# A change to a kernel

A Trainium2 kernel in raw Bass. Each change is traced through the code before it is run; then its result is given, and at the end why.

## The inputs

From the reference program:

~~~python
D_MODEL = 1024
BATCH = 1
SEQ = 128
DEPTH = 2
DEC_BATCH = 1
DEC_SEQ = 256
PAST_LEN = 128
GRID_W = 64
N_EVEN = (DEPTH + 1) // 2
N_ODD = DEPTH // 2
D_A = D_MODEL // 2
D_B = D_MODEL // 2
B_GROUPS = 4
CHUNK = 128
D_EVEN_IN = 3 * D_A + 2 * D_B
D_C = D_MODEL // 4
C_GROUPS = 4
C_GW = D_C // C_GROUPS
N_HEADS = 12
QK_NOPE = 64
QK_ROPE = 32
V_DIM = 64
Q_LORA = 384
KV_LORA = 256
D_ODD_IN = D_C + Q_LORA + KV_LORA + QK_ROPE
ROPE_BASE = 10000.0
Q_BLOCK = 128
N_GROUPS_MOE = 4
EXPERTS_PER_GROUP = 4
N_EXPERTS = N_GROUPS_MOE * EXPERTS_PER_GROUP
TOP_K = 2
D_EXPERT = 256
EPS = 1e-6
MOD_SCALE = 0.5
kernel_name = "hybrid_diffusion_prefix_step"
~~~

The reference program's inputs, by name, type and shape:

~~~text
x_prompt: float32 [1, 128, 1024]
x_sample: float32 [1, 256, 1024]
cache_ckv: float32 [1, 1, 128, 256]
cache_kpe: float32 [1, 1, 128, 32]
c: float32 [1, 1024]
c_ctx: float32 [1024]
mod_w: float32 [2, 1024, 6144]
mod_b: float32 [2, 6144]
norm1_g: float32 [2, 1024]
norm2_g: float32 [2, 1024]
ev_w_in: float32 [1, 1024, 2560]
ev_conv_w: float32 [1, 3, 512]
ev_sgu_norm_g: float32 [1, 512]
ev_sgu_w: float32 [1, 4, 128, 128]
ev_sgu_b: float32 [1, 4, 128]
ev_w_out: float32 [1, 1024, 1024]
od_w_in: float32 [1, 1024, 928]
od_q_norm_g: float32 [1, 384]
od_w_uq: float32 [1, 384, 1152]
od_kv_norm_g: float32 [1, 256]
od_w_ukv: float32 [1, 256, 1536]
od_w_out: float32 [1, 1024, 1024]
moe_wg: float32 [2, 1024, 4]
moe_bg: float32 [2, 4]
moe_we: float32 [2, 1024, 4, 4]
moe_be: float32 [2, 4, 4]
moe_w1: float32 [2, 16, 1024, 256]
moe_w3: float32 [2, 16, 1024, 256]
moe_w2: float32 [2, 16, 256, 1024]
final_norm_g: float32 [1024]
~~~

## The kernel

This version passes the check below. Parts that the changes do not touch are left out, as marked.

~~~python
from contextlib import ExitStack
import concourse.bass as bass
from concourse import mybir
F32 = mybir.dt.float32
I32 = mybir.dt.int32
ALU = mybir.AluOpType
ACT = mybir.ActivationFunctionType
AX = mybir.AxisListType.X
P = 128
D = 1024
DC = D // P
TILES = 3
T = TILES * P
GRID_W = 64
EPS = 1e-6
NH, NOPE, ROPE, VD = 12, 64, 32, 64
QH = NOPE + ROPE
QL, KVL, DCF = 384, 256, 256
Z_Q, Z_KV, Z_PE, Z_END = DCF, DCF + QL, DCF + QL + KVL, DCF + QL + KVL + ROPE
NE, NG, EPG, DE = 16, 4, 4, 256
SLOT = 2048
NSLOT = 12
HALF = P // 2
PAIRS = NE // 2
UNROLL = 2
TURNS = PAIRS // UNROLL
STEPS = PAIRS + (2 * T - PAIRS) // HALF + 1
T_CUM, T_ALL, T_ROUNDS, T_END = 0, 8, 9, 17
SCALE = float(QH) ** -0.5
# ... lines 30 to 36 stand in the diff
            ev_w_in, ev_conv_w, ev_sgu_norm_g, ev_sgu_w, ev_sgu_b, ev_w_out, od_w_in, od_q_norm_g,
            od_w_uq, od_kv_norm_g, od_w_ukv, od_w_out, moe_wg, moe_bg, moe_we, moe_be, moe_w1,
            moe_w3, moe_w2, final_norm_g, consts, y_prompt, y_sample, new_ckv, new_kpe):
    with ExitStack() as ctx:
# ... lines 41 to 43 left out
        def S(name):
            if name not in sems:
                sems[name] = ctx.enter_context(nc.semaphore(name))
            return sems[name]
        TIMES = dict(mod_mm=1, mod_row=1, mod_cmm=1, mod_col=1, norm_root=3, norm_xn=3, norm_tr=3, norm_hT_act=3,
                     norm_hT_dve=3, gate_rows=4, gate_rows_mm=4, out_mm=6, x1=3, x2=3, router_mm=1,
                     gdiff=1, gexp=1, ediff=1, eexp=1, h_tr=3, h_act=3, h_dve=3, mask=1, rank_mm=1, table=1, onehot=1,
                     meta_mm=1, meta=1, y_sum=3)
        def L(k, name, n):
            return S(name), TIMES[name] * k + n
        RING = NSLOT * SLOT
        pool = sb("pool", [P, RING + 8112])
        SCR = RING
        x = sb("x", [P, TILES, D])
        hT = sb("hT", [P, DC, T])
        xn = sb("xn", [P, TILES, D])
        yT = sb("yT", [P, DC, T])
        mrow = [sb(f"mrow{l}", [P, 3, 512]) for l in range(2)]
        ga = sb("ga", [P, 2, D])
        cst = sb("cst", [P, C_END])
# ... lines 64 to 80 left out
        ps = ctx.enter_context(nc.psum_tensor("ps", [P, 8, 512], F32))
        ident = cst[:, C_ID:C_ID + P]
        def scratch(at, n, base=SCR):
            assert base + at + n <= RING + 8112
            return pool[:, base + at:base + at + n]
# ... lines 86 to 93 left out
        OB = SCR - SLOT
        q = scratch(0, TILES * NH * QH, OB).rearrange("p (t n) -> p t n", t=3)
        z = scratch(3456, 3 * Z_END, OB).rearrange("p (t n) -> p t n", t=3)
        o = scratch(3456, 3 * NH * VD, OB).rearrange("p (t n) -> p t n", t=3)
        qT = scratch(6240, 2 * T, OB).rearrange("p (b n) -> p b n", b=2)
        kT = scratch(7008, 1024, OB).rearrange("p (b n) -> p b n", b=2)
        pr_s = scratch(8032, 896, OB)
        prT = scratch(8928, 896, OB)
        rtmp = scratch(8032, 768, OB).rearrange("p (k n) -> p k n", k=4)
# ... lines 103 to 111 stand in the diff
        fmid = [hT[:, :, :].rearrange("p a b -> p (a b)")[:, 2304:3072].rearrange("p (k n) -> p k n", k=2), qT]
        vv = xn[:, :, :].rearrange("p a b -> p (a b)").rearrange("p (t n) -> p t n", t=4)
        select = scratch(0, TILES * P).rearrange("p (t n) -> p t n", t=TILES)
        other = scratch(TILES * P, TILES * P).rearrange("p (t n) -> p t n", t=TILES)
        hTe = scratch(D, D)
        ys = scratch(2 * D, D)
        sil = scratch(3072, DE)
        hid = scratch(3328, DE)
        hidT = scratch(3584, DE).rearrange("p (c n) -> p c n", c=2)
        condraw = scratch(5900, 2 * DC).rearrange("p (r c) -> p r c", r=2)
        rt = scratch(3840, 1800)
# ... lines 123 to 146 stand in the diff
            s0 = cursor[0] if cursor[0] + n <= limit else 0
            cursor[0] = s0 + n
# ... lines 149 to 163 left out
        def expert_places(l, order):
            waits, before = [owner.get(s) for s in range(NSLOT)], list(count)
# ... lines 166 to 169 left out
            return waits, before, order
# ... lines 171 to 174 left out
        for name, at, used in (("v", 2048, ("v_mm", 3)), ("gate_c", 512, ("conv_mm", 4)), ("xa", 1024, ("conv_mm", 4)),
                               ("gate_b", 0, ("conv_mm", 4)), ("u", 1536, ("sgu_mm", 4))):
# ... lines 177 to 204 left out
            def link(self, ins):
                self.n += 1
                ins.then_inc(self.sem, 1)
                self.eng.wait_ge(self.sem, self.n if self.turn is None else self.turn * self.per + self.n)
# ... lines 209 to 216 left out
        def bank2(b, n):
            return ps[:, b:b + 2, :].rearrange("p b n -> p (b n)")[:, 0:n]
# ... lines 219 to 225 stand in the diff
        def _(sp):
            def steps_until(l, entry):
                return sp.value_load(table[0:1, l, entry], min_val=1, max_val=STEPS)
# ... lines 229 to 241 left out
            def expert_load(l, k, e, u):
                s, w = 3 * u + k, (moe_w1, moe_w3, moe_w2)[k]
                sp.dma_start(pool[:, s * SLOT:(s + 1) * SLOT],
                             w[l, bass.ds(e, 1)].rearrange("a (p c) n -> p (a c n)", p=P)).then_inc(S(f"slot{s}"), 16)
# ... lines 246 to 267 left out
            def biases():
                sp.wait_ge(S("rows_zero"), 2)
                for l in range(2):
                    for r in range(2):
                        for j in range(4):
                            sp.dma_start(mrow[l][32 * j + r:32 * j + r + 1, :, :],
                                         mod_b[l].rearrange("(i j n) -> j i n", i=3, j=4)[j:j + 1]).then_inc(S("bias"), 16)
# ... lines 275 to 303 left out
        def _(gps):
            for l in range(2):
                nc.gpsimd.memset(mrow[l][:, :, :], 0.0).then_inc(S("rows_zero"), 1)
# ... lines 307 to 314 left out
            def rows_out(l):
                row_of = idx[:, :]
                gps.wait_ge(*L(l, "meta", 1))
# ... lines 318 to 320 left out
                with gps.Fori(2, n + 2) as j:
                    gps.wait_ge(S(f"L{l}_ys"), j)
                    gps.nop()
                    nc.gpsimd.tensor_copy(idx_now[:, :], row_of[:, bass.ds(j, 1)]).then_inc(S(f"L{l}_idx_now"), 1)
                    gps.wait_ge(*L(l, "meta", 1))
# ... lines 326 to 329 left out
            def row_sums(l):
                for t in range(TILES):
                    gps.wait_ge(S(f"y_rows{t}"), 32 * (l + 1))
                    a, b = (yg[k][:, t * D:(t + 1) * D] for k in range(2))
                    nc.gpsimd.tensor_tensor(a, a, b, ALU.add).then_inc(S("y_sum"), 1)
# ... lines 335 to 354 left out
        def _(act):
            a_ = nc.scalar
            ch = Chain(act, "act_chain")
            def row(src, n):
                return src.rearrange("(a n) -> a n", a=1).broadcast_to((P, n))
# ... lines 360 to 368 left out
            def squares(name, ready, dst, src, out):
                act.wait_ge(S(ready[0]), ready[1])
                a_.activation(dst, src, ACT.Square, accum_out=out).then_inc(S(name + "_ss"), 1)
# ... lines 372 to 374 left out
            def norm_evacuate(l, w):
                scale, shift = norm_columns(l, w)
                act.wait_ge(S(f"norm_cols{2 * l + w}"), 1)
                for t in range(TILES):
                    act.wait_ge(*L(2 * l + w, "norm_tr", t + 1))
                    for cc in range(HT_ACT):
                        ins = a_.activation(hT[:, cc, t * P:(t + 1) * P], bank2(2 * t, D)[:, cc * P:(cc + 1) * P],
                                            ACT.Identity, bias=shift(cc, cond_of(t)), scale=scale(cc, cond_of(t)))
                    ins.then_inc(S("norm_hT_act"), 1)
            def router_exps(l):
                act.wait_ge(*L(l, "gdiff", 1))
                a_.activation(R["gexp"], R["gdiff"], ACT.Exp).then_inc(S("gexp"), 1)
                act.wait_ge(*L(l, "ediff", 1))
# ... lines 388 to 409 stand in the diff
                            .then_inc(S(f"y_rows{t}"), 16)
# ... lines 411 to 417 stand in the diff
            a_.activation(cs32[:, :, 0:2], condraw[:, :, :].rearrange("p r c -> p c r"), ACT.Silu).then_inc(S("cs32"), 1)
            norm_squares("early", 16 * N_EARLY)
# ... lines 420 to 422 left out
            for j in range(4):
# ... lines 424 to 426 left out
                a_.activation(gcs, ps[:, (3, 6)[j % 2], 0:T], ACT.Copy).then_inc(S("gate_c"), 1)
            act.wait_ge(S("sgu_tr"), 1)
            a_.activation(sguT, ps[:, 1, :].rearrange("p (g n) -> p g n", g=4), ACT.Copy).then_inc(S("sguT"), 1)
# ... lines 430 to 438 stand in the diff
            for t in range(TILES):
                act.wait_ge(S("z_mm"), 2 * t + 2)
                ch.link(a_.activation(z[:, t, 512:Z_END], ps[:, 2 * t + 1, 0:Z_END - 512], ACT.Copy))
# ... lines 442 to 447 left out
            for cc in range(3):
                act.wait_ge(S("qn_tr"), cc + 1)
                a_.activation(qnT[:, cc, :], ps[:, cc, 0:T], ACT.Copy, scale=qg[:, cc:cc + 1]).then_inc(S("qnT"), 1)
            for t in range(TILES):
                act.wait_ge(S("q_mm"), t + 1)
                for n, w in ((0, 512), (1, 512), (2, 128)):
                    ins = a_.activation(q[:, t, n * 512:n * 512 + w], ps[:, 3 * (t % 2) + n, 0:w], ACT.Copy)
                ins.then_inc(S("q_out"), 1)
            def k_pair(g):
                act.wait_ge(S("k_mm"), g + 1)
                for b in range(2):
                    ins = a_.activation(kT[0:NOPE, b, :], ps[b * NOPE:(b + 1) * NOPE, 0, :], ACT.Copy)
                ins.then_inc(S("kT"), 1)
            k_pair(0)
# ... lines 462 to 481 stand in the diff
                act.wait_ge(S("y"), t + 1)
                act.dma_start(y_prompt[0] if t == 0 else y_sample[0, (t - 1) * P:t * P, :], xn[:, t, :]) \
# ... lines 484 to 487 left out
        def _(dve):
            v_ = nc.vector
# ... lines 490 to 499 stand in the diff
                if i != 1:
                    w, v = ((0, 1), None, (1, 0))[i]
                    v_.scalar_tensor_tensor(scg[l][:, w], modcol[l][:, i, :, v, :], 1.0,
                                            gcol[:, l, w, :].unsqueeze(2).broadcast_to((P, DC, 2)), ALU.add, ALU.mult) \
                        .then_inc(S(f"norm_cols{2 * l + w}"), 1)
# ... lines 505 to 508 left out
            def norm_evacuate(l, w):
                scale, shift = norm_columns(l, w)
# ... lines 511 to 517 left out
            def project_out(l):
                dve.wait_ge(*L(2 * l + 0, "gate_rows", 4))
                for t in range(TILES):
                    for n in range(2):
                        dve.wait_ge(*L(l, "out_mm", 2 * t + n + 1))
                        link(v_.tensor_tensor(xn[:, t, n * 512:n * 512 + 512], ps[:, 2 * t + n, :],
                                              ga[:, cond_of(t), n * 512:n * 512 + 512], ALU.mult))
                    v_.tensor_tensor(x[:, t, :], x[:, t, :], xn[:, t, :], ALU.add).then_inc(S("x1"), 1)
            def first_of(dst, values, top):
                b = (P, TILES, 4)
                link(v_.tensor_tensor(R["cand"], values, top.broadcast_to(b), ALU.is_equal))
                link(v_.tensor_tensor(R["cand"], R["cand"], first.broadcast_to(b), ALU.mult))
                link(v_.tensor_reduce(R["cmax"], R["cand"], AX, ALU.max))
                link(v_.tensor_tensor(dst, R["cand"], R["cmax"].broadcast_to(b), ALU.is_equal))
# ... lines 532 to 538 stand in the diff
                v_.tensor_tensor(R["gdiff"], glog, R["gmax"].broadcast_to(b), ALU.subtract).then_inc(S("gdiff"), 1)
                first_of(R["ghot"], glog, R["gmax"])
                link(v_.tensor_tensor(R["esel4"], elog, R["ghot"].unsqueeze(3).broadcast_to(b44), ALU.mult))
                link(v_.tensor_reduce(R["esel"], R["esel4"].rearrange("p t g e -> p t e g"), AX, ALU.add))
                link(v_.tensor_reduce(R["top1"], R["esel"], AX, ALU.max))
                first_of(R["hot1"], R["esel"], R["top1"])
                link(v_.scalar_tensor_tensor(R["rest"], R["hot1"], NEG, R["esel"], ALU.mult, ALU.add))
                link(v_.tensor_reduce(R["top2"], R["rest"], AX, ALU.max))
# ... lines 547 to 556 left out
            def place_tokens(l):
                b44, b2n = (P, TILES, 4, 4), (P, TILES, 2, NE)
                for k, name in enumerate(("hot1", "hot2")):
                    link(v_.tensor_tensor(hot[:, :, k].rearrange("p t (g e) -> p t g e", g=NG),
                                          R["ghot"].unsqueeze(3).broadcast_to(b44), R[name].unsqueeze(2).broadcast_to(b44), ALU.mult))
# ... lines 562 to 571 stand in the diff
                link(v_.tensor_tensor(s1, s3, rounds, ALU.subtract))
# ... lines 573 to 579 stand in the diff
                for e in range(2):
                    link(v_.tensor_tensor(prod.rearrange("p t k (q e) -> p t k q e", e=2)[:, :, :, :, e].rearrange("p t k q -> p (t k) q"),
# ... lines 582 to 590 stand in the diff
                link(v_.tensor_tensor(place_hot, cst[:, C_IOTA:C_IOTA + P].unsqueeze(1).unsqueeze(1).broadcast_to((P, TILES, 2, P)),
                                      R["place"].unsqueeze(3).broadcast_to((P, TILES, 2, P)), ALU.is_equal))
                bs, bs1 = (P, TILES, 2, STEPS), (P, TILES, 2, STEPS + 1)
                steps_hot = R["steps_hot"].rearrange("p t (k n) -> p t k n", k=2)
                rhs = R["steps_rhs"].rearrange("p t (v k n) -> p t v k n", v=2, k=2)
                link(v_.tensor_tensor(steps_hot, cst[:, C_IOTA:C_IOTA + STEPS + 1].unsqueeze(1).unsqueeze(1).broadcast_to(bs1),
                                      R["step"].unsqueeze(3).broadcast_to(bs1), ALU.is_equal))
                steps_now = steps_hot[:, :, :, 0:STEPS]
                numbers = cst[:, C_TOK:C_HALF].rearrange("p (t k) -> p t k", k=2)
# ... lines 600 to 609 stand in the diff
            def experts(l):
                steps_hot = R["steps_hot"].rearrange("p t (k n) -> p t k n", k=2)
                def select_tokens(at, ready):
                    for k in range(2):
                        out = (select, other)[k]
                        ins = v_.tensor_tensor(out, place_hot[:, :, k, :], steps_hot[:, :, k, at].broadcast_to((P, TILES, P)), ALU.mult)
                    ins.then_inc(S(f"L{l}_select_parts"), 1)
# ... lines 617 to 638 stand in the diff
                    dve.wait_ge(*L(l, "y_sum", t + 1))
                    a = yg[0][:, t * D:(t + 1) * D]
                    link(v_.tensor_tensor(a, a, ga[:, cond_of(t), :], ALU.mult))
                    v_.tensor_tensor(x[:, t, :], x[:, t, :], a, ALU.add).then_inc(S("x2"), 1)
            dve.wait_ge(S("early"), 16 * N_EARLY)
            normalise(0)
            mod_round(0, 0)
# ... lines 646 to 650 left out
            for j in range(4):
# ... lines 652 to 663 left out
                v_.tensor_tensor(yT[:, j, :], cv, ps[:, b2, 0:T], ALU.mult).then_inc(S("y_conv"), 1)
            for g in range(4):
                dve.wait_ge(S("sgu_mm"), g + 1)
                link(v_.scalar_tensor_tensor(sv.rearrange("p (t n) -> p t n", t=TILES),
                                             ps[:, (1, 4)[g % 2], 0:T].rearrange("p (t n) -> p t n", t=TILES),
                                             sgug[:, g:g + 1], sgub[:, g, :].unsqueeze(1).broadcast_to((P, TILES, P)),
                                             ALU.mult, ALU.add))
                link(v_.tensor_tensor(yT[:, 4 + g, :], sv, ps[:, (2, 3)[g % 2], 0:T], ALU.mult))
                dve.sem_inc(S("y_sgu"), 1)
            mod_round(0, 1)
            project_out(0)
            mod_round(0, 2)
            normalise(1)
# ... lines 677 to 683 stand in the diff
            normalise(2)
            norm_evacuate(1, 0)
# ... lines 686 to 734 left out
            for t in (1, 2):
                dve.wait_ge(S("q_out"), t + 1)
                qpe = q[:, t, :].rearrange("p (h n) -> p h n", h=NH)[:, :, NOPE:QH].rearrange("p h (k a n) -> p h k a n", k=2, a=2)
                for k in range(2):
# ... lines 739 to 747 left out
                    link(v_.tensor_tensor(two, tmp[2], tmp[3], ALU.add))
            dve.sem_inc(S("q_rot"), 1)
            for kt in range(4):
                dve.wait_ge(S("v2_mm"), kt + 1)
                v_.tensor_copy(vv[:, kt, :], bank2((6, 3)[kt % 2], NH * VD)).then_inc(S("vv"), 1)
            def head_probs_out(h):
# ... lines 754 to 780 stand in the diff
            head_out(NH - 1)
            for t in range(TILES):
# ... lines 783 to 792 left out
            dve.wait_ge(S("finalg"), 16)
# ... lines 794 to 798 left out
        def _(pe):
            mm, tr = nc.tensor.matmul, nc.tensor.transpose
            def mod_round(l, i):
                mod_rows(l, i)
                mod_columns(l, i)
            def mod_rows(l, i):
                for j in range(4):
                    arrived(pe, f"mod{l}.{4 * i + j}")
                w = [weight(f"mod{l}.{4 * i + j}", DC, 512) for j in range(4)]
                for cc in range(DC):
                    for j in range(4):
                        ins = mm(ps[32 * j:32 * j + 32, 7, :], cs32[:, cc, :], w[j][:, cc, :], start=cc == 0, stop=cc == DC - 1)
                ins.then_inc(S("mod_mm"), 1)
            def mod_columns(l, i):
                pe.wait_ge(*L(3 * l + i, "mod_row", 1))
                pick = ident.rearrange("p (v h a) -> p h v a", v=2, h=2)
                for cc in range(DC):
                    for h in range(2):
                        ins = mm(ps[64 * h:64 * h + 64, 6, 4 * cc:4 * cc + 4], mrow[l][:, i, cc::DC], pick[:, h, :, 0:2],
                                 start=True, stop=True)
                ins.then_inc(S("mod_cmm"), 1)
            def norm_transposes(l, w):
                for t in range(TILES):
                    pe.wait_ge(*L(2 * l + w, "norm_xn", t + 1))
                    for cc in range(DC):
                        ins = tr(bank2(2 * t, D)[:, cc * P:(cc + 1) * P], xn[:, t, cc::DC], ident)
                    ins.then_inc(S("norm_tr"), 1)
# ... lines 826 to 839 stand in the diff
                    for n in range(2):
                        for k in range(DC):
                            ins = mm(ps[:, 2 * t + n, :], yT[:, k, t * P:(t + 1) * P],
                                     weight(parts[k // 4], 4, D)[:, k % 4, n * 512:n * 512 + 512], start=k == 0, stop=k == DC - 1)
                        ins.then_inc(S("out_mm"), 1)
            def router(l):
                for t in range(TILES):
# ... lines 847 to 884 stand in the diff
                    w2 = [pool[:, (3 * (2 * u + e) + 2) * SLOT:3 * (2 * u + e + 1) * SLOT]
# ... lines 886 to 902 stand in the diff
                        for cc in range(2):
                            for e, m in enumerate(halves):
# ... lines 905 to 913 stand in the diff
                            pe.wait_ge(S(f"slot{s}"), i * 16 + 16 * (before[s] + 1))
                        pe.nop()
                        so_far = pe.value_load(table[0:1, l, bass.ds(i * UNROLL + (T_CUM + u), 1)], min_val=0, max_val=STEPS)
                        rounds = pe.value_load(table[0:1, l, bass.ds(i * UNROLL + (T_ROUNDS + u), 1)], min_val=1, max_val=T // HALF)
                        with pe.Fori(0, rounds) as r:
                            step(so_far + r, u)
                n = pe.value_load(table[0:1, l, T_ALL:T_ALL + 1], min_val=PAIRS, max_val=STEPS)
# ... lines 921 to 965 left out
            mod_round(0, 1)
            pe.wait_ge(*L(1, "mod_col", 1))
            gate_rows(0, 0)
            arrived(pe, "out0.0")
            arrived(pe, "out0.1")
            project_out(0, ("out0.0", "out0.1"))
            pe.wait_ge(*L(0, "gate_rows", 4))
# ... lines 973 to 985 stand in the diff
            norm_transposes(1, 0)
            wait_hT(1, 0)
            for half in range(2):
                arrived(pe, f"in1.{half}")
                w = weight(f"in1.{half}", 4, Z_END)
# ... lines 991 to 999 left out
            pe.wait_ge(*L(1, "gate_rows", 4))
# ... lines 1001 to 1057 left out
            def head_probs(h):
                pe.wait_ge(S("probs"), h + 1)
                for m in range(7):
                    ins = tr(bank2(4, 7 * P)[:, m * P:(m + 1) * P], pr_s[:, m * P:(m + 1) * P], ident)
                ins.then_inc(S("p_tr"), 1)
# ... lines 1063 to 1104 stand in the diff
            for t in range(TILES):
                for k in range(6):
                    ins = tr(bank2(2 * t, 6 * P)[:, k * P:(k + 1) * P], o[:, t, k * P:(k + 1) * P], ident)
                ins.then_inc(S("o_tr"), 1)
            pe.wait_ge(*L(4, "mod_col", 1))
            gate_rows(1, 0)
            pe.wait_ge(S("y_att"), 3)
            arrived(pe, "out1.0")
            arrived(pe, "out1.1")
# ... lines 1114 to 1123 stand in the diff
    import numpy as np
    out = np.zeros((P, C_END), np.float64)
    out[:, C_ID:C_ID + P] = np.eye(P)
    p = np.arange(P)
    gw = DCF // 4
    for at, n, tiles in ((C_CS1, P, 1), (C_CS2, 2 * P, 2)):
        for k in range(tiles):
            ang = 2 * np.pi * ((np.outer(p + k * P, np.arange(n))) % n) / n
            scale = 1.0 / np.sqrt(n * gw)
# ... lines 1133 to 1140 left out
    for t in range(2):
        tok = t * P + p
        for k, pos in enumerate((tok // GRID_W, tok % GRID_W)):
            ang = (pos.astype(np.float32)[:, None] * inv[None, :]).astype(np.float32)
            out[:, C_COS + 16 * t + 8 * k:C_COS + 16 * t + 8 * k + 8] = np.cos(ang)
            out[:, C_SIN + 16 * t + 8 * k:C_SIN + 16 * t + 8 * k + 8] = np.sin(ang)
    out[:, C_FIRST:C_TRI] = np.arange(4, 0, -1)
    out[:, C_TRI:C_IOTA] = p[:, None] < p[None, :]
    out[:, C_IOTA:C_TOK] = p
    for t in range(TILES):
# ... lines 1151 to 1156 stand in the diff
       "od_w_uq", "od_kv_norm_g", "od_w_ukv", "od_w_out", "moe_wg", "moe_bg", "moe_we", "moe_be", "moe_w1",
       "moe_w3", "moe_w2", "final_norm_g"]
OUTS = [(1, P, D), (1, 2 * P, D), (1, 1, P, KVL), (1, 1, P, ROPE)]
def kernel(**inputs):
    import numpy as np
# ... lines 1162 to 1176 left out
~~~

## The check

Each version is built for the chip and then run in the instruction-level simulator with its race detector on. The run must end, and the outputs must be finite and agree with the reference within bounds. A version can fail by a data race, a semaphore race, a deadlock, NaN or inf, wrong values, a read of memory that it has not written, or a refusal by the build. The simulator fills memory that was never written with NaN and refuses most reads of bytes that still belong to an earlier tile. The race detector takes semaphore waits and drains, with what follows from them, as order. Queue order serves between TensorE's matmuls and transposes, except in the row-tile case below; on another engine it does not order a compute instruction's write after an earlier compute instruction's read, whatever the distance. It also counts as data races, when nothing orders them, two engines on one PSUM bank and 32-partition quadrant, reads included; two matmuls from different row tiles of one tiling mode into one bank and quadrant; and two Pool instructions in which different Q7 cores both read or both write the same 16 partitions, the cores being counted from each operand's start partition. A wait on an engine's compute instruction covers its earlier compute instructions. Most reads of SBUF or PSUM bytes last written under another tensor's name are refused, padding included.

## Change 1, to the kernel above

~~~diff
--- before.py
+++ after.py
@@ -30,7 +30,7 @@
 NEG = -3.0e38
 FAR = 65536.0
 C_ID, C_CS1, C_CS2, C_CC, C_COS, C_SIN, C_FIRST = 0, 128, 384, 1408, 1664, 1696, 1728
-C_TRI, C_IOTA, C_TOK, C_HALF, C_ONE, C_END = 1732, 1860, 1988, 1994, 2010, 2011
+C_TRI, C_IOTA, C_TOK, C_HALF, C_ONE, C_OVER, C_END = 1732, 1860, 1988, 1994, 2010, 2011, 2017
 def cond_of(tile):
     return 0 if tile == 0 else 1
 def program(nc, x_prompt, x_sample, cache_ckv, cache_kpe, c, c_ctx, mod_w, mod_b, norm1_g, norm2_g,
@@ -103,9 +103,9 @@
         ckv = scratch(8928, 256, OB)
         kpe = scratch(9184, 4 * ROPE, OB).rearrange("p (t n) -> p t n", t=4)
         kvg = scratch(9904, KVL, OB)
-        nmax = scratch(9824, 3, OB)
-        psum_of = scratch(9828, 3, OB)
-        pinv = scratch(9832, 3, OB)
+        nmax = scratch(9824, 6, OB).rearrange("p (b t) -> p b t", b=2)
+        psum_of = scratch(9830, 6, OB).rearrange("p (b t) -> p b t", b=2)
+        pinv = scratch(9836, 3, OB)
         ktmp = scratch(9840, 64, OB).rearrange("p (k n) -> p k n", k=4)
         qnT = hT[:, 0:3, :]
         kvT = hT[:, 3:6, :].rearrange("p a b -> p (a b)")[:, 0:1024].rearrange("p (c n) -> p c n", c=2)
@@ -123,24 +123,28 @@
         gate_in = scratch(5700, STEPS)
         yg = [yT[:, :, :].rearrange("p a b -> p (a b)"), scratch(0, 3 * D)]
         finalg = scratch(6144, 1024)
-        def scores(t):
-            return (ps[:, 2, 0:P], ps[:, 2, P:512], ps[:, 3, 0:T])[t]
+        def scores(h, t):
+            b = (2, 6)[h % 2]
+            return (ps[:, b, 0:P], ps[:, b, P:512], ps[:, b + 1, 0:T])[t]
         def probs(t):
             return pr_s[:, (0, P, P + T)[t]:(P, P + T, P + 2 * T)[t]]
         R, at = {}, 0
         for name, n in (("logits", 20), ("gmax", 1), ("gdiff", 4), ("gexp", 4), ("cand", 4), ("cmax", 1), ("ghot", 4),
                         ("esel4", 16), ("esel", 4), ("top1", 1), ("hot1", 4), ("rest", 4), ("top2", 1), ("ediff", 1),
                         ("hot2", 4), ("eexp", 1), ("gsum", 1), ("den", 1), ("w1", 1), ("w2", 1), ("weights", 2),
-                        ("hot", 32), ("mask", 16), ("prod", 32), ("rank", 2), ("before", 2), ("half", 2), ("round", 2),
+                        ("hot", 32), ("mask", 16), ("prod", 32), ("rank", 2), ("before", 2), ("half", 2), ("past", 2 * (T // HALF - 1)), ("round", 2),
                         ("step", 2), ("place", 2), ("steps_hot", 2 * STEPS + 2), ("steps_rhs", 4 * STEPS)):
             R[name] = rt[:, at:at + TILES * n].rearrange("p (t n) -> p t n", t=TILES)
             at += TILES * n
         assert at + 6 * P <= 1800
         place_hot = rt[:, at:at + 6 * P].rearrange("p (t k n) -> p t k n", t=TILES, k=2)
+        R["past"] = R["past"].rearrange("p t (k m) -> p t k m", k=2)
         R["esel4"] = R["esel4"].rearrange("p t (g e) -> p t g e", g=NG)
         hot = R["hot"].rearrange("p t (k n) -> p t k n", k=2)
         prod = R["prod"].rearrange("p t (k n) -> p t k n", k=2)
         pairs = scratch(5740, 5 * PAIRS).rearrange("p (m q) -> p m q", m=5)
+        past = scratch(5780, PAIRS * (T // HALF)).rearrange("p (q m) -> p q m", q=PAIRS)
+        limits = cst[:, C_OVER:C_END]
         first = cst[:, C_FIRST:C_TRI].unsqueeze(1)
         landed, loads, owner, count, cursor = {}, [], {}, [0] * NSLOT, [0]
         def item(name, n, src, shape, used, limit=NSLOT):
@@ -219,7 +223,6 @@
         N_EARLY, N_LATE = 7, 22
         def row(src, n):
             return src.rearrange("(a n) -> a n", a=1).broadcast_to((P, n))
-        GATE_BANK = (6, 0)
         HT_ACT = 4
         block = ctx.enter_context(nc.Block())
         @block.sync
@@ -388,22 +391,25 @@
                 a_.activation(R["eexp"], R["ediff"], ACT.Exp).then_inc(S("eexp"), 1)
             def by_tokens(l):
                 for t in range(TILES):
+                    if t == 1:
+                        router_exps(l)
                     act.wait_ge(*L(l, "h_tr", t + 1))
                     a_.activation(xn[:, t, :], bank2(2 * t, D), ACT.Copy).then_inc(S("h_act"), 1)
             def experts(l):
                 def turned_tokens(j):
-                    act.wait_ge(S(f"L{l}_x_tr"), j + 1)
+                    act.wait_ge(S(f"L{l}_x_3"), j + 1)
                     a_.activation(hTe[:, 0:512], ps[:, 2, :], ACT.Copy).then_inc(S(f"L{l}_hTe_act"), 1)
                 turned_tokens(0)
                 n = act.value_load(table[0:1, l, T_ALL:T_ALL + 1], min_val=PAIRS, max_val=STEPS - 1)
                 with act.Fori(0, n) as j:
                     act.wait_ge(S(f"L{l}_up_mm"), j + 1)
                     a_.activation(sil, ps[:, 0, 0:DE], ACT.Silu).then_inc(S(f"L{l}_silu"), 1)
-                    turned_tokens(j + 1)
                     act.wait_ge(S(f"L{l}_hid_tr"), j + 1)
                     a_.activation(hidT, ps[:, 1, 0:DE].rearrange("p (c n) -> p c n", c=2), ACT.Copy) \
                         .then_inc(S(f"L{l}_hidT"), 1)
+                    turned_tokens(j + 1)
                 act.wait_ge(S(f"L{l}_stored"), n * 16)
+                act.wait_ge(S(f"L{l}_select"), n + 2)
                 for t in range(TILES):
                     for k in range(2):
                         act.dma_start(yg[k][:, t * D:(t + 1) * D], y_rows[k * T + t * P:k * T + (t + 1) * P, :]) \
@@ -411,7 +417,7 @@
             def gate_rows(l, k):
                 for n in range(4):
                     act.wait_ge(*L(2 * l + k, "gate_rows_mm", n + 1))
-                    a_.activation(ga[:, n // 2, (n % 2) * 512:(n % 2 + 1) * 512], ps[:, GATE_BANK[k] + n % 2, :], ACT.Copy) \
+                    a_.activation(ga[:, n // 2, (n % 2) * 512:(n % 2 + 1) * 512], ps[:, 6 + n % 2, :], ACT.Copy) \
                         .then_inc(S("gate_rows"), 1)
             act.wait_ge(S("cond"), 32)
             act.wait_ge(S("cs32_zero"), 1)
@@ -430,9 +436,8 @@
             gate_rows(0, 0)
             norm_squares("x1", 0)
             norm_evacuate(0, 1)
+            gate_rows(0, 1)
             by_tokens(0)
-            gate_rows(0, 1)
-            router_exps(0)
             experts(0)
             norm_squares("x2", 0)
             norm_evacuate(1, 0)
@@ -462,20 +467,19 @@
             for h in range(NH):
                 act.wait_ge(S("nmax"), h + 1)
                 for t in range(TILES):
-                    ins = a_.activation(probs(t), scores(t), ACT.Exp, bias=nmax[:, t:t + 1], scale=SCALE,
-                                        accum_out=psum_of[:, t:t + 1])
+                    ins = a_.activation(probs(t), scores(h, t), ACT.Exp, bias=nmax[:, h % 2, t:t + 1], scale=SCALE,
+                                        accum_out=psum_of[:, h % 2, t:t + 1])
                 ins.then_inc(S("probs"), 1)
-                if h % 2 and h + 1 < NH:
+                if h % 2 == 0 and h + 2 < NH:
                     k_pair(h // 2 + 1)
                 act.wait_ge(S("p_tr"), h + 1)
                 a_.activation(prT[:, 0:512], ps[:, 4, :], ACT.Copy).then_inc(S("pT_act"), 1)
             gate_rows(1, 0)
             norm_squares("x1", TILES)
             norm_evacuate(1, 1)
+            gate_rows(1, 1)
+            act.dma_start(finalg, row(final_norm_g, D)).then_inc(S("finalg"), 16)
             by_tokens(1)
-            act.dma_start(finalg, row(final_norm_g, D)).then_inc(S("finalg"), 16)
-            gate_rows(1, 1)
-            router_exps(1)
             experts(1)
             norm_squares("x2", TILES)
             for t in range(TILES):
@@ -490,10 +494,14 @@
             ch = Chain(dve, "dve_chain")
             link = ch.link
             def mod_round(l, i):
+                mod_rows(l, i)
+                mod_columns(l, i)
+            def mod_rows(l, i):
                 dve.wait_ge(*L(3 * l + i, "mod_mm", 1))
                 if l == 0 and i == 0:
                     dve.wait_ge(S("bias"), 16 * 16)
                 v_.tensor_tensor(mrow[l][:, i, :], ps[:, 7, :], mrow[l][:, i, :], ALU.add).then_inc(S("mod_row"), 1)
+            def mod_columns(l, i):
                 dve.wait_ge(*L(3 * l + i, "mod_cmm", 1))
                 link(v_.tensor_copy(modcol[l][:, i].rearrange("p c v r -> p (c v r)"), ps[:, 6, 0:4 * DC]))
                 dve.sem_inc(S("mod_col"), 1)
@@ -532,7 +540,7 @@
             def router(l):
                 b, b44 = (P, TILES, 4), (P, TILES, 4, 4)
                 dve.wait_ge(*L(l, "router_mm", 1))
-                link(v_.tensor_tensor(R["logits"], ps[:, 6, 0:TILES * 20].rearrange("p (t n) -> p t n", t=TILES),
+                link(v_.tensor_tensor(R["logits"], ps[:, 0, 0:TILES * 20].rearrange("p (t n) -> p t n", t=TILES),
                                       rb[:, l, :].unsqueeze(1).broadcast_to((P, TILES, 20)), ALU.add))
                 glog, elog = R["logits"][:, :, 0:NG], R["logits"][:, :, NG:].rearrange("p t (g e) -> p t g e", g=NG)
                 link(v_.tensor_reduce(R["gmax"], glog, AX, ALU.max))
@@ -562,10 +570,10 @@
                 v_.tensor_tensor(R["mask"], hot[:, :, 0], hot[:, :, 1], ALU.add).then_inc(S("mask"), 1)
                 dve.wait_ge(*L(l, "rank_mm", 1))
                 most, rounds, s1, s2, s3 = (pairs[:, m, :] for m in range(5))
-                link(v_.tensor_reduce(most, ps[:, 7, 48:64].rearrange("p (q e) -> p q e", e=2), AX, ALU.max))
-                link(v_.tensor_scalar(rounds, most, float(HALF), 1.0, ALU.is_gt, ALU.add))
-                for m in range(2, T // HALF):
-                    link(v_.scalar_tensor_tensor(rounds, most, float(m * HALF), rounds, ALU.is_gt, ALU.add))
+                link(v_.tensor_reduce(most, ps[:, 3, 48:64].rearrange("p (q e) -> p q e", e=2), AX, ALU.max))
+                over = (P, PAIRS, T // HALF)
+                link(v_.tensor_tensor(past, most.unsqueeze(2).broadcast_to(over), limits.unsqueeze(1).broadcast_to(over), ALU.is_gt))
+                link(v_.tensor_reduce(rounds, past, AX, ALU.add))
                 for src, dst, d in ((rounds, s1, 1), (s1, s2, 2), (s2, s3, 4)):
                     v_.tensor_copy(dst[:, 0:d], src[:, 0:d])
                     link(v_.tensor_tensor(dst[:, d:], src[:, d:], src[:, 0:PAIRS - d], ALU.add))
@@ -573,7 +581,7 @@
                 v_.tensor_copy(table[:, l, T_CUM:T_CUM + PAIRS], s1)
                 v_.tensor_copy(table[:, l, T_ROUNDS:T_END], rounds)
                 v_.tensor_copy(table[:, l, T_ALL:T_ALL + 1], s3[:, PAIRS - 1:PAIRS]).then_inc(S("table"), 1)
-                for name, of in (("rank", ps[:, 7, 0:48].rearrange("p (t n) -> p t n", t=TILES).unsqueeze(2).broadcast_to(b2n)),
+                for name, of in (("rank", ps[:, 3, 0:48].rearrange("p (t n) -> p t n", t=TILES).unsqueeze(2).broadcast_to(b2n)),
                                  ("half", cst[:, C_HALF:C_HALF + NE].unsqueeze(1).unsqueeze(1).broadcast_to(b2n))):
                     link(v_.tensor_tensor(prod, hot, of, ALU.mult))
                     link(v_.tensor_reduce(R[name], prod, AX, ALU.add))
@@ -582,9 +590,10 @@
                                           hot.rearrange("p t k (q e) -> p t k q e", e=2)[:, :, :, :, e].rearrange("p t k q -> p (t k) q"),
                                           s1.unsqueeze(1).broadcast_to((P, 2 * TILES, PAIRS)), ALU.mult))
                 link(v_.tensor_reduce(R["before"], prod, AX, ALU.add))
-                link(v_.tensor_scalar(R["round"], R["rank"], float(HALF), None, ALU.is_ge))
-                for m in range(2, T // HALF):
-                    link(v_.scalar_tensor_tensor(R["round"], R["rank"], float(m * HALF), R["round"], ALU.is_ge, ALU.add))
+                over = (P, TILES, 2, T // HALF - 1)
+                link(v_.tensor_tensor(R["past"], R["rank"].unsqueeze(3).broadcast_to(over),
+                                      limits[:, 1:].unsqueeze(1).unsqueeze(1).broadcast_to(over), ALU.is_ge))
+                link(v_.tensor_reduce(R["round"], R["past"], AX, ALU.add))
                 link(v_.tensor_tensor(R["step"], R["before"], R["round"], ALU.add))
                 link(v_.scalar_tensor_tensor(R["place"], R["round"], -float(HALF), R["rank"], ALU.mult, ALU.add))
                 link(v_.tensor_tensor(R["place"], R["place"], R["half"], ALU.add))
@@ -600,10 +609,12 @@
                 v_.tensor_tensor(rhs[:, :, 0], steps_now, numbers.unsqueeze(3).broadcast_to(bs), ALU.mult)
                 v_.tensor_tensor(rhs[:, :, 1], steps_now, R["weights"].unsqueeze(3).broadcast_to(bs), ALU.mult) \
                     .then_inc(S("onehot"), 1)
+                if l == 0:
+                    mod_rows(1, 0)
                 dve.wait_ge(*L(l, "meta_mm", 1))
-                v_.tensor_copy(gate_in, ps[:, 6, STEPS:2 * STEPS])
+                v_.tensor_copy(gate_in, ps[:, 4, STEPS:2 * STEPS])
                 none = R["steps_rhs"].rearrange("p t n -> p (t n)")[:, 0:STEPS]
-                found = ps[:, 6, 0:STEPS]
+                found = ps[:, 4, 0:STEPS]
                 link(v_.tensor_scalar(none, found, 0.0, FAR, ALU.is_equal, ALU.mult))
                 v_.scalar_tensor_tensor(idx[:, 2:], found, -1.0, none, ALU.add, ALU.add) \
                     .then_inc(S("meta"), 1)
@@ -617,22 +628,24 @@
                     dve.wait_ge(S(f"L{l}_select_parts"), ready)
                     v_.tensor_tensor(select, select, other, ALU.add).then_inc(S(f"L{l}_select"), 1)
                 def turned_tokens(j):
-                    dve.wait_ge(S(f"L{l}_x_tr"), j + 1)
+                    dve.wait_ge(S(f"L{l}_x_7"), j + 1)
                     v_.tensor_copy(hTe[:, 512:D], ps[:, 3, :]).then_inc(S(f"L{l}_hTe_dve"), 1)
                 select_tokens(slice(0, 1), 1)
                 turned_tokens(0)
                 select_tokens(slice(1, 2), 2)
+                if l == 0:
+                    mod_columns(1, 0)
                 dve.sem_inc(S(f"L{l}_ys"), 1)
                 n = dve.value_load(table[0:1, l, T_ALL:T_ALL + 1], min_val=PAIRS, max_val=STEPS - 1)
                 with dve.Fori(0, n) as j:
                     dve.wait_ge(S(f"L{l}_silu"), j + 1)
                     v_.scalar_tensor_tensor(hid, ps[:, 0, DE:2 * DE], gate_in[:, bass.ds(j, 1)], sil, ALU.mult, ALU.mult) \
                         .then_inc(S(f"L{l}_hid"), 1)
-                    turned_tokens(j + 1)
-                    select_tokens(bass.ds(j + 2, 1), j + 3)
                     dve.wait_ge(S(f"L{l}_down_mm"), j + 1)
                     dve.wait_ge(S(f"L{l}_stored"), j * 16)
                     v_.tensor_copy(ys, bank2(4, D)).then_inc(S(f"L{l}_ys"), 1)
+                    turned_tokens(j + 1)
+                    select_tokens(bass.ds(j + 2, 1), j + 3)
             def experts_out(l):
                 dve.wait_ge(*L(2 * l + 1, "gate_rows", 4))
                 for t in range(TILES):
@@ -677,7 +690,6 @@
             norm_evacuate(0, 1)
             router(0)
             place_tokens(0)
-            mod_round(1, 0)
             experts(0)
             mod_round(1, 1)
             experts_out(0)
@@ -754,27 +766,32 @@
                 dve.wait_ge(S("probs"), h + 1)
                 if h:
                     dve.wait_ge(S("o_out"), h)
-                v_.reciprocal(pinv, psum_of)
+                v_.reciprocal(pinv, psum_of[:, h % 2])
                 dve.wait_ge(S("p_tr"), h + 1)
                 v_.tensor_copy(prT[:, 512:7 * P], ps[:, 5, 0:7 * P - 512]).then_inc(S("pT_dve"), 1)
             def head_out(h):
                 dve.wait_ge(S("o_mm"), h + 1)
-                v_.tensor_tensor(o[:, :, h * VD:(h + 1) * VD], ps[:, 6 + h % 2, 0:3 * VD].rearrange("p (t n) -> p t n", t=3),
+                v_.tensor_tensor(o[:, :, h * VD:(h + 1) * VD], ps[:, 1, 0:3 * VD].rearrange("p (t n) -> p t n", t=3),
                                  pinv.unsqueeze(2).broadcast_to((P, 3, VD)), ALU.mult).then_inc(S("o_out"), 1)
             dve.wait_ge(S("new_kv"), 32)
             def head_q(h):
                 dve.wait_ge(S("qT_tr"), h + 1)
-                v_.tensor_copy(qT[0:QH, h % 2, :], ps[0:QH, 1, 0:T]).then_inc(S("qT"), 1)
+                v_.tensor_copy(qT[0:QH, h % 2, :], ps[0:QH, 0, 0:T]).then_inc(S("qT"), 1)
+            def head_maxima(h):
+                dve.wait_ge(S("s_mm"), h + 1)
+                for t in range(TILES):
+                    ins = v_.tensor_reduce(nmax[:, h % 2, t:t + 1], scores(h, t), AX, ALU.max)
+                link(ins)
+                v_.tensor_scalar(nmax[:, h % 2], nmax[:, h % 2], -SCALE, None, ALU.mult).then_inc(S("nmax"), 1)
             mod_round(1, 2)
             head_q(0)
+            head_maxima(0)
+            head_q(1)
             for h in range(NH):
-                dve.wait_ge(S("s_mm"), h + 1)
-                for t in range(TILES):
-                    ins = v_.tensor_reduce(nmax[:, t:t + 1], scores(t), AX, ALU.max)
-                link(ins)
-                v_.tensor_scalar(nmax, nmax, -SCALE, None, ALU.mult).then_inc(S("nmax"), 1)
                 if h + 1 < NH:
-                    head_q(h + 1)
+                    head_maxima(h + 1)
+                if h + 2 < NH:
+                    head_q(h + 2)
                 if h:
                     head_out(h - 1)
                 head_probs_out(h)
@@ -826,14 +843,14 @@
             def wait_hT(l, w, n=TILES):
                 pe.wait_ge(*L(2 * l + w, "norm_hT_act", n))
                 pe.wait_ge(*L(2 * l + w, "norm_hT_dve", n))
-            def gate_rows(l, k):
+            def gate_rows(l, k, parts=range(4)):
                 i, v = ((1, 0), (2, 1))[k]
-                for n in range(4):
+                for n in parts:
                     r, half = n // 2, n % 2
                     if n >= 2:
                         pe.wait_ge(*L(2 * l + k, "gate_rows", n - 1))
                     at = 64 * v + 32 * half + r
-                    mm(ps[:, GATE_BANK[k] + n % 2, :], ident[:, at:at + 1].broadcast_to((P, P)), mrow[l][:, i, :], start=True, stop=True) \
+                    mm(ps[:, 6 + n % 2, :], ident[:, at:at + 1].broadcast_to((P, P)), mrow[l][:, i, :], start=True, stop=True) \
                         .then_inc(S("gate_rows_mm"), 1)
             def project_out(l, parts):
                 for t in range(TILES):
@@ -847,38 +864,43 @@
                     wait_hT(l, 1, t + 1)
                     for at, w, n in ((0, wg, NG), (NG, we, NE)):
                         for cc in range(DC):
-                            ins = mm(ps[:, 6, 20 * t + at:20 * t + at + n], hT[:, cc, t * P:(t + 1) * P], w[:, l, cc, :],
+                            ins = mm(ps[:, 0, 20 * t + at:20 * t + at + n], hT[:, cc, t * P:(t + 1) * P], w[:, l, cc, :],
                                      start=cc == 0, stop=cc == DC - 1)
                 ins.then_inc(S("router_mm"), 1)
             def by_tokens(l):
+                pe.wait_ge(*L(l, "gdiff", 1))
                 for t in range(TILES):
                     for cc in range(DC):
                         ins = tr(bank2(2 * t, D)[:, cc * P:(cc + 1) * P], hT[:, cc, t * P:(t + 1) * P], ident)
                     ins.then_inc(S("h_tr"), 1)
-            def place_tokens(l):
+            def rank_tokens(l):
+                pe.wait_ge(*L(l, "h_act", 2))
                 pe.wait_ge(*L(l, "mask", 1))
                 ones = cst[:, C_ONE:C_ONE + 1].broadcast_to((P, P))
-                for t in range(TILES + 1):
-                    for s in range(min(t + 1, TILES)):
-                        ins = mm(ps[:, 7, NE * t:NE * (t + 1)], cst[:, C_TRI:C_TRI + P] if s == t else ones, R["mask"][:, s, :],
-                                 start=s == 0, stop=s == min(t, TILES - 1))
+                for s in range(TILES):
+                    mm(ps[:, 3, NE * s:NE * (s + 1)], cst[:, C_TRI:C_TRI + P], R["mask"][:, s, :], start=s == 0, stop=s == 0)
+                    after = TILES - s
+                    ins = mm(ps[:, 3, NE * (s + 1):NE * (TILES + 1)].rearrange("p (t n) -> p t n", t=after), ones,
+                             R["mask"][:, s:s + 1, :].broadcast_to((P, after, NE)), start=s == 0, stop=s == TILES - 1)
                 ins.then_inc(S("rank_mm"), 1)
+            def place_tokens(l):
+                pe.wait_ge(*L(l, "h_act", 3))
                 pe.wait_ge(*L(l, "onehot", 1))
                 rhs = R["steps_rhs"].rearrange("p t (v k n) -> p t v k n", v=2, k=2)
                 for t in range(TILES):
                     for k in range(2):
-                        ins = mm(ps[:, 6, 0:2 * STEPS], place_hot[:, t, k, :], rhs[:, t, :, k, :],
+                        ins = mm(ps[:, 4, 0:2 * STEPS], place_hot[:, t, k, :], rhs[:, t, :, k, :],
                                  start=(t, k) == (0, 0), stop=(t, k) == (TILES - 1, 1))
                 ins.then_inc(S("meta_mm"), 1)
             def experts(l):
                 before = places[l][1]
-                def turn_tokens(j):
-                    pe.wait_ge(S(f"L{l}_select"), j + 1)
-                    for cc in range(DC):
+                def turn_tokens(chunks):
+                    for cc in chunks:
                         for t in range(TILES):
                             ins = mm(bank2(2, D)[:, cc * P:(cc + 1) * P], xn[:, t, cc * P:(cc + 1) * P], select[:, t, :],
                                      start=t == 0, stop=t == TILES - 1)
-                    ins.then_inc(S(f"L{l}_x_tr"), 1)
+                    if cc in (3, 7):
+                        ins.then_inc(S(f"L{l}_x_{cc}"), 1)
                 def step(j, u):
                     w13 = [pool[:, 3 * (2 * u + e) * SLOT:(3 * (2 * u + e) + 2) * SLOT]
                            .rearrange("p (k c n) -> p k c n", k=2, c=DC) for e in range(2)]
@@ -886,17 +908,20 @@
                           .rearrange("p (c n) -> p c n", c=2) for e in range(2)]
                     halves = [slice(e * HALF, (e + 1) * HALF) for e in range(2)]
                     pe.wait_ge(S(f"L{l}_hTe_act"), j + 1)
-                    pe.wait_ge(S(f"L{l}_hTe_dve"), j + 1)
                     for cc in range(DC):
+                        if cc == 4:
+                            pe.wait_ge(S(f"L{l}_hTe_dve"), j + 1)
                         for e, m in enumerate(halves):
                             ins = mm(ps[m, 0, :], hTe.rearrange("p (c n) -> p c n", c=DC)[:, cc, m], w13[e][:, :, cc, :],
                                      start=cc == 0, stop=cc == DC - 1)
                     ins.then_inc(S(f"L{l}_up_mm"), 1)
-                    turn_tokens(j + 1)
+                    pe.wait_ge(S(f"L{l}_select"), j + 2)
+                    turn_tokens((0, 1))
                     pe.wait_ge(S(f"L{l}_hid"), j + 1)
                     for cc in range(2):
                         ins = tr(ps[:, 1, cc * P:(cc + 1) * P], hid[:, cc::2], ident)
                     ins.then_inc(S(f"L{l}_hid_tr"), 1)
+                    turn_tokens((2, 3))
                     pe.wait_ge(S(f"L{l}_hidT"), j + 1)
                     pe.wait_ge(S(f"L{l}_ys"), j + 1)
                     for n in range(2):
@@ -905,9 +930,10 @@
                                 ins = mm(ps[m, 4 + n, :], hidT[:, cc, m], w2[e][:, cc, n * 512:n * 512 + 512],
                                          start=cc == 0, stop=cc == 1)
                     ins.then_inc(S(f"L{l}_down_mm"), 1)
+                    turn_tokens(range(4, DC))
                 pe.wait_ge(*L(l, "h_act", 3))
-                turn_tokens(0)
-                pe.wait_ge(*L(2 * l + 1, "gate_rows", 4))
+                pe.wait_ge(S(f"L{l}_select"), 1)
+                turn_tokens(range(DC))
                 with pe.Fori(0, TURNS) as i:
                     for u in range(UNROLL):
                         for s in range(6 * u, 6 * u + 6):
@@ -973,13 +999,14 @@
             mod_round(0, 2)
             norm_transposes(0, 1)
             pe.wait_ge(*L(2, "mod_col", 1))
+            gate_rows(0, 1, (0, 1))
             router(0)
+            gate_rows(0, 1, (2, 3))
             by_tokens(0)
-            pe.wait_ge(*L(0, "h_act", 1))
-            gate_rows(0, 1)
+            rank_tokens(0)
+            mod_rows(1, 0)
             place_tokens(0)
-            pe.wait_ge(*L(0, "meta", 1))
-            mod_round(1, 0)
+            mod_columns(1, 0)
             experts(0)
             pe.wait_ge(*L(3, "mod_col", 1))
             mod_round(1, 1)
@@ -1063,42 +1090,52 @@
             def head_values(h):
                 pe.wait_ge(S("pT_act"), h + 1)
                 pe.wait_ge(S("pT_dve"), h + 1)
-                if h >= 2:
-                    pe.wait_ge(S("o_out"), h - 1)
+                if h:
+                    pe.wait_ge(S("o_out"), h)
                 for t in range(TILES):
                     keys = ((0, 0),) if t == 0 else tuple((1 + k, 1 + 3 * (t - 1) + k) for k in range(3))
                     for n, (kt, m) in enumerate(keys):
-                        ins = mm(ps[:, 6 + h % 2, t * VD:(t + 1) * VD], prT[:, m * P:(m + 1) * P],
+                        ins = mm(ps[:, 1, t * VD:(t + 1) * VD], prT[:, m * P:(m + 1) * P],
                                  vv[:, kt, h * VD:(h + 1) * VD], start=n == 0, stop=n == len(keys) - 1)
                 ins.then_inc(S("o_mm"), 1)
             def k_pair(g):
+                if g:
+                    pe.wait_ge(S("qT"), 2 * g + 1)
                 for cc in range(2):
                     for b in range(2):
                         ins = mm(ps[b * NOPE:(b + 1) * NOPE, 0, :], ukv[:, cc, 2 * g + b, 0:NOPE], kvT[:, cc, :],
                                  start=cc == 0, stop=cc == 1)
                 ins.then_inc(S("k_mm"), 1)
             def head_q(h):
-                for t in range(TILES):
-                    ins = tr(ps[0:QH, 1, t * P:(t + 1) * P], q[:, t, h * QH:(h + 1) * QH], ident)
+                if h:
+                    pe.wait_ge(S("qT"), h)
+                pe.wait_ge(S("kT"), max(h - 1, 0) // 2 + 1)
+                for t in range(TILES):
+                    ins = tr(ps[0:QH, 0, t * P:(t + 1) * P], q[:, t, h * QH:(h + 1) * QH], ident)
                 ins.then_inc(S("qT_tr"), 1)
+            def head_scores(h):
+                pe.wait_ge(S("kT"), h // 2 + 1)
+                pe.wait_ge(S("qT"), h + 1)
+                for t in range(TILES):
+                    ins = mm(scores(h, t), qT[0:QH, h % 2, t * P:(t + 1) * P], kT[0:QH, h % 2, 0:P] if t == 0 else kT[0:QH, h % 2, P:512],
+                             start=True, stop=True)
+                ins.then_inc(S("s_mm"), 1)
             mod_rows(1, 2)
             k_pair(0)
+            mod_columns(1, 2)
             head_q(0)
-            mod_columns(1, 2)
             pe.wait_ge(*L(5, "mod_col", 1))
+            head_scores(0)
+            head_q(1)
             for h in range(NH):
-                pe.wait_ge(S("kT"), h // 2 + 1)
-                pe.wait_ge(S("qT"), h + 1)
-                for t in range(TILES):
-                    ins = mm(scores(t), qT[0:QH, h % 2, t * P:(t + 1) * P], kT[0:QH, h % 2, 0:P] if t == 0 else kT[0:QH, h % 2, P:512],
-                             start=True, stop=True)
-                ins.then_inc(S("s_mm"), 1)
                 if h + 1 < NH:
-                    head_q(h + 1)
-                if h % 2 and h + 1 < NH:
-                    k_pair(h // 2 + 1)
+                    head_scores(h + 1)
+                if h + 2 < NH:
+                    head_q(h + 2)
                 if h:
                     head_values(h - 1)
+                if h % 2 == 0 and h + 2 < NH:
+                    k_pair(h // 2 + 1)
                 head_probs(h)
             head_values(NH - 1)
             pe.wait_ge(S("o_out"), NH)
@@ -1114,10 +1151,11 @@
             project_out(1, ("out1.0", "out1.1"))
             pe.wait_ge(*L(2, "gate_rows", 4))
             norm_transposes(1, 1)
+            gate_rows(1, 1, (0, 1))
             router(1)
+            gate_rows(1, 1, (2, 3))
             by_tokens(1)
-            pe.wait_ge(*L(1, "h_act", 1))
-            gate_rows(1, 1)
+            rank_tokens(1)
             place_tokens(1)
             experts(1)
 def constants():
@@ -1151,6 +1189,8 @@
         out[:, C_TOK + 2 * t:C_TOK + 2 * t + 2] = p[:, None] + P * t + 1 + np.array([0, T])
     out[:, C_HALF:C_ONE] = HALF * (np.arange(NE) % 2)
     out[:, C_ONE] = 1
+    out[:, C_OVER:C_END] = HALF * np.arange(T // HALF)
+    out[:, C_OVER] = -1
     return out.astype(np.float32)
 INS = ["x_prompt", "x_sample", "cache_ckv", "cache_kpe", "c", "c_ctx", "mod_w", "mod_b", "norm1_g", "norm2_g",
        "ev_w_in", "ev_conv_w", "ev_sgu_norm_g", "ev_sgu_w", "ev_sgu_b", "ev_w_out", "od_w_in", "od_q_norm_g",
~~~

### Trace

1. The diff, in its order.
   - Constants: `C_OVER` added, `C_END` 2017; `limits` is 6 columns of `cst`.
   - Scratch: `nmax` and `psum_of` become 2×3, `pinv` moves to 9836; `R["past"]` (10 per tile) and `past` at 5780 are new.
   - `scores(h, t)` alternates banks 2/3 and 6/7.
   - `GATE_BANK` goes; the gate rows always use banks 6/7.
   - ScalarE: `router_exps` moves inside `by_tokens`; `turned_tokens` waits on `x_3` and moves after `hidT`; a new `select` wait; `gate_rows` and `finalg` move earlier.
   - VectorE: `mod_round` is split; logits move to bank 0, rank to bank 3, meta to bank 4; rounds come by compare and reduce; `x_7` waits; attention is pipelined by one head.
   - TensorE: `gate_rows` parts, `rank_tokens`, `turn_tokens(chunks)` with `x_3`/`x_7`, a reordered `step`, pipelined attention.
   - Host: the `C_OVER` columns are filled.

2. Space. STEPS = 8 + 760//64 + 1 = 20. The `R` widths sum to 80 through `weights`, 182 through `place`, then 42 and 80: 304. 3·304 = 912, plus 768 is 1680 ≤ 1800. `past` covers 5780–5828, below `condraw` at 5900. `nmax` 9824–9830, `psum_of` 9830–9836 and `pinv` 9836–9839 stop before `ktmp` at 9840. No overlap.

3. Rounds. `limits` is −1, 64, 128, 192, 256, 320. `most > limits` summed is 1 plus the count of passed multiples, as before. `rank >= limits[:, 1:]` has 5 columns, and `R["past"]` is (3, 2, 5). The values match the removed loops.

4. Rank matmuls: does `start` on bank 3 lose a sum? At s=0 the triangle matmul writes 0:16 and the ones matmul starts on 16:64. Its start clears the bank's bits but not the data, as the Trainium skill's PSUM page says, and 0:16 receives nothing more. s=1 adds to 16:32 and 32:64; s=2 to 32:48 and 48:64. Each tile gets its own triangle plus the earlier ones, and 48:64 gets the total. Correct.

5. Bank moves. `router` writes bank 0 after `wait_hT(l, 1, 1)`, so both evacuations of banks 0/1 are done. `by_tokens` waits `gdiff`, which follows the linked read of bank 0. `rank_tokens` waits `h_act` 2 before bank 3. `h_act` comes after ScalarE's `gate_rows(0, 1)`, so `mod_rows(1, 0)` on bank 7 is also covered. Meta on bank 4 waits `h_act` 3. The removed `meta` wait: the next write to bank 4 is the down matmul, behind `hid`, a later VectorE instruction. Ordered.

6. Does `router_exps` inside `by_tokens` block? At t=1 ScalarE waits `gdiff` and `ediff`. TensorE needs only `gdiff` for all three transposes, and `mask` arrives before `rank_tokens` proceeds. The full path to `ediff` lies partly in left-out lines; the printed `gexp` comes before the `ediff` wait, so no cycle shows.

7. Attention, h=0. TensorE has run `head_scores(0)` and `head_q(1)`. `head_scores(1)` needs `qT` 2; VectorE's `head_q(1)` follows `head_maxima(0)`, which needs `s_mm` 1. Then `head_q(2)`; `k_pair(1)` waits `qT` 3, given by VectorE's `head_q(2)` in its h=0 trip. ScalarE takes `k_pair(1)` after the exps, then `p_tr`. At h=1 `head_scores(2)` needs `kT` 2, which is given, and banks 2/3 were freed by `probs` 1. At h=8 `k_pair(5)` waits `qT` 11; at h=9 `head_q(11)` waits `kT` 6. `head_scores(11)` runs at h=10. `psum_of[h % 2]` is rewritten after `nmax` h+1, which follows the reciprocal of h−2. `pinv` is rewritten after `o_out` h. Attention is consistent.

8. The expert prologue: who gives ScalarE its first `x_3`? `turned_tokens(0)` has `act.wait_ge(S(f"L{l}_x_3"), j + 1)`, so it needs x_3 ≥ 1. TensorE runs `turn_tokens(range(DC))`. Its body is `for cc in chunks:`, and `if cc in (3, 7):` sits at the same indentation as that `for`. The test therefore runs once, after the loop, on the last `cc`.
   - `range(8)`: last cc = 7, so only `x_7` goes to 1; `x_3` stays 0.
   - `(0, 1)`: last cc = 1, no increment.
   - `(2, 3)`: last cc = 3, `x_3` +1.
   - `range(4, 8)`: last cc = 7, `x_7` +1.

9. The consequence for layer 0. VectorE passes `x_7` ≥ 1 and gives `hTe_dve` 1. ScalarE stands at `x_3` ≥ 1 with the value 0. TensorE enters `step`, whose first instruction is `pe.wait_ge(S(f"L{l}_hTe_act"), j + 1)`, that is `hTe_act` ≥ 1. Only ScalarE's stalled `turned_tokens(0)` increments `hTe_act`. The next `x_3` increment is `turn_tokens((2, 3))` inside this same step, after that wait. ScalarE waits on TensorE and TensorE on ScalarE. The name carries `L{l}`, so no other layer feeds it, and the printed code has no other `x_3` increment. The cycle holds for every input.

10. Other places in experts. With `turned_tokens(j + 1)` now after `hidT` on ScalarE, the last write of `hTe[:, 0:512]` is no longer covered by the chain `hidT` → `down_mm` → `ys` → `stored`. `select` n+2 follows VectorE's `x_7` wait, which does not depend on `hTe_act`. The gather into `yg[1]` for t=1 (scratch D to 2D, which is `hTe`) is then issued by ScalarE with nothing waiting for that activation: a possible write-write race. It lies after the loop, beyond step 9's stop.

11. Forecast: the run should stop in layer 0's expert stage, ScalarE on `x_3` ≥ 1 and TensorE on `hTe_act` ≥ 1. This is certain on every schedule and met before the race of step 10, which would only be reached after the loop. A deadlock is expected.

Verdict before the run: it deadlocks (chance of passing: 3 in 100).

### Result

The version deadlocked.

~~~text
DeadlockException: Deadlock detected!
simulate(): machine quiescent with 41 timeline(s) still parked — deadlock:
  core 0 I-2661: parked on SemWait { wait: SyncWait { sync_type: semaphore, id: 172, ant_name: Some("L0_hTe_act"), wait_mode: sem_ge_reg, wait_value: None, wait_reg: Some("PE_tmp_2658") }, receive_overhead_ns: 29 }
  core 0 I-3982: parked on SemWait { wait: SyncWait { sync_type: semaphore, id: 121, ant_name: Some("L0_up_mm"), wait_mode: sem_ge_reg, wait_value: None, wait_reg: Some("SP_tmp_load_table_151") }, receive_overhead_ns: 0 }
  core 0 I-4003: parked on SemWait { wait: SyncWait { sync_type: semaphore, id: 138, ant_name: Some("L0_ys"), wait_mode: sem_ge_reg, wait_value: None, wait_reg: Some("Pool_Pool_rows_out_fori_486_i_snap_489") }, receive_overhead_ns: 8 }
[cut]
~~~

## Trying a fix

Steps 8 and 9 found this fault: `if cc in (3, 7):` runs after the loop, so TensorE's I-2661 parks on `L0_hTe_act`, id 172, while `x_3` stays 0. The other two printed lines, SP on `L0_up_mm` and Pool on `L0_ys`, follow. Step 10's unordered gather needs its own wait.

~~~diff
--- before.py
+++ after.py
@@ -411,4 +411,5 @@
                 act.wait_ge(S(f"L{l}_stored"), n * 16)
                 act.wait_ge(S(f"L{l}_select"), n + 2)
+                act.wait_ge(S(f"L{l}_hTe_act"), n + 1)
                 for t in range(TILES):
                     for k in range(2):
@@ -900,6 +901,6 @@
                             ins = mm(bank2(2, D)[:, cc * P:(cc + 1) * P], xn[:, t, cc * P:(cc + 1) * P], select[:, t, :],
                                      start=t == 0, stop=t == TILES - 1)
-                    if cc in (3, 7):
-                        ins.then_inc(S(f"L{l}_x_{cc}"), 1)
+                        if cc in (3, 7):
+                            ins.then_inc(S(f"L{l}_x_{cc}"), 1)
                 def step(j, u):
                     w13 = [pool[:, 3 * (2 * u + e) * SLOT:(3 * (2 * u + e) + 2) * SLOT]
~~~

The prologue now gives one `x_3` and one `x_7`, and each step adds one of each, so both reach n + 1 and all `turned_tokens` waits are met. `hTe_act` also ends at n + 1, which makes the new wait reachable and orders the last activation before the gather over `hTe`. Bank 2 is read while bank 3 is filled, so they do not collide. The remaining risk is a fault in the large reordering that the early stop hid. Chance of passing: 77 in 100.

The patched version passed the check.

The pass confirms that both indented lines end the deadlock; the patched version was not run on a chip. The patch cures the fault and keeps the split into `x_3` and `x_7` and the new order of the step. The added `hTe_act` wait closes the gap that step 10 read from the code, but no run tested it alone. It gives up only a gather issued before the last activation ends.

## Why change 1 failed

The rule comes from the code: a wait needs an increment that can be reached without passing that wait. Before the change, one `x_tr` increment followed all the chunks, so its place after the loop was right for every call.

A chip would hang too; the Trainium skill's page on hangs names an unsatisfiable set of semaphore waits as a usual cause.

The trace in hindsight. Step 8 decided it, by running the test after the loop for each of the four calls; step 9 closed the cycle, and the message agrees.

Step 10's second fault, the gather into `hTe` with no wait for the last activation, was never reached by a run without the added wait, so it rests on the code. The patched version adds `act.wait_ge(S(f"L{l}_hTe_act"), n + 1)`, which closes it; the removed order, with `turned_tokens(j + 1)` before the `hidT` activation, had protected it. Step 10's words that the `x_7` wait does not depend on `hTe_act` hold only for the last count: `x_7` n + 1 follows `hTe_act` n, but not `hTe_act` n + 1, the one that the gather needs.

Step 6 rested partly on left-out lines on the path to `ediff`. The parked TensorE wait lies in `step`, past the new router order in layer 0, so that doubt is settled there. The pass settles it for layer 1, and the attention order of step 7, in the simulator.

To carry over. When one semaphore is split into several raised inside a chunked loop, check the indentation of the increment and count, for every call's chunk list, which semaphores it raises before the first waiter needs them.
